# A change to a kernel

A Trainium2 kernel in raw Bass. Each change is traced through the code before it is run; then its result is given, and at the end why.

## The inputs

From the reference program:

~~~python
D_MODEL = 1024
BATCH = 1
SEQ = 512
DEPTH = 1
D_MIX = D_MODEL
CONV_CH = D_MIX // 2
CONV_WIDTH = 31
FOX_HEADS = 8
FOX_HEAD_DIM = 64
FOX_WIDTH = FOX_HEADS * FOX_HEAD_DIM
Q_BLOCK = 128
N_MEM = 256
MEM_HEADS = 4
MEM_HEAD_DIM = 128
MEM_INNER = MEM_HEADS * MEM_HEAD_DIM
D_FF = 4 * D_MODEL
EPS = 1e-6
NEG_INF = -1e30
IN_COLS = 2 * CONV_CH + 3 * FOX_WIDTH + FOX_HEADS
DEPTH_2 = 2
N_MIXERS = 2
N_MLA_LAYERS = (DEPTH_2 + 1) // N_MIXERS
N_HYENA_LAYERS = DEPTH_2 // N_MIXERS
MLA_HEADS = 8
QK_NOPE_DIM = 128
QK_ROPE_DIM = 64
V_HEAD_DIM = 128
Q_LORA_RANK = 384
KV_LORA_RANK = 256
MLA_IN_DIM = Q_LORA_RANK + KV_LORA_RANK + QK_ROPE_DIM
ROPE_THETA = 10000.0
HYENA_ORDER = 2
HYENA_EMB_DIM = 33
HYENA_FILTER_WIDTH = 64
HYENA_FAST_DECAY = 0.3
HYENA_SLOW_DECAY = 1.5
HYENA_TARGET = 1e-2
SHORT_CONV_WIDTH = 3
D_FF_2 = 2816
FFN_CONV_WIDTH = 3
NORM_EPS = 1e-5
RMS_EPS = 1e-6
DEEPNORM_ALPHA = (2.0 * DEPTH_2) ** 0.25
DEEPNORM_BETA = (8.0 * DEPTH_2) ** -0.25
def setup_inputs(seed=0):
    out = dict(first_inputs(seed))
    for name, value in second_inputs(seed + 1).items():
        if name != "x":
            out[name + "_2"] = value
    return out
def setup_inputs(seed=0):
    import zlib
    import numpy as np
    out = dict(_drawn_inputs(seed))
    spreads = {}
    factors = {'mla_g_q_2': 8.0,
     'mla_g_kv_2': 8.0,
     'hy_freq_2': 4.566,
     'hy_d_bias_2': 4.884,
     'ln1_b_2': 2.675}
    for name, (base, spread) in spreads.items():
        noise = np.random.default_rng([zlib.crc32(name.encode()), seed]).standard_normal(out[name].shape)
        drawn = base * np.exp(spread * noise) if base else spread * noise
        out[name] = __import__('jax').numpy.asarray(drawn.astype(out[name].dtype))
    for name, factor in factors.items():
        out[name] = (out[name] * factor).astype(out[name].dtype)
    return out
~~~

## The kernel

This version passes the check below. Parts that the changes do not touch are left out, as marked.

~~~python
from contextlib import ExitStack
import numpy as np
import concourse.bass as bass
from concourse import mybir
F = mybir.dt.float32
R = mybir.dt.float32r
I32 = mybir.dt.int32
ALU = mybir.AluOpType
ACT = mybir.ActivationFunctionType
AX = mybir.AxisListType.X
S = 512
D = 1024
# ... lines 13 to 37 left out
CHUNKS = [
# ... lines 39 to 42 left out
    *[("w_mq", i, 2048) for i in range(2)], *[("w_mo", i, 2048) for i in range(2)],
    *[("w_up", i, 2048) for i in range(16)], *[("w_down", i, 2048) for i in range(16)],
    *[("mla_in", i, 2048) for i in range(3)],
# ... lines 46 to 55 left out
CH = {}
# ... lines 57 to 59 left out
THIRD = {CH["w_mv"][1]: (64, 72), CH["w_mq"][0]: (32, 40), CH["w_up"][1]: (72, 80), CH["mla_in"][1]: (48, 80),
         CH["mla_o"][-1] + 2: (60, 68), CH["hy_o"][-1] + 2: (60, 68), CH["down2_0"][-1] + 2: (76, 84)}
PIECES = {CH["w_mq"][1], CH["w_mo"][0], *THIRD}
# ... lines 63 to 66 left out
    def then_inc(self, sem, n):
        return self
QUIET = Quiet()
class Values:
# ... lines 71 to 79 left out
    def now(self, sem):
        return sem, self.count.get(id(sem), 0)
    def at(self, *name):
        if not self.final:
            return None, 0
        return self.value[name]
# ... lines 86 to 88 left out
    def wait_ge(self, sem, value):
        if self.eng is None or self.passed.get(id(sem), 0) >= value:
            return
        self.eng.wait_ge(sem, value)
        self.passed[id(sem)] = value
# ... lines 94 to 141 left out
        self.n, self.order, self.slot, self.before = n, [], {}, {}
# ... lines 143 to 145 left out
        self.before[name] = self.order[k - self.n] if k >= self.n else None
# ... lines 147 to 195 left out
def build(nc, t):
# ... lines 197 to 202 left out
    with es:
        psum = [es.enter_context(nc.psum_tensor(f"ps{i}", [128, 512], F)) for i in range(8)]
        acc, act_tile, dve_tile, pool_tile = sem("acc"), sem("act_tile"), sem("dve_tile"), sem("pool_tile")
# ... lines 206 to 216 left out
        V = Values()
        up, at, now = V.up, V.at, V.now
# ... lines 219 to 289 left out
        Y1 = sb("Y1", A + 101, [128, 8, 512])
# ... lines 291 to 337 left out
        def bank(*group):
            return psum[bank_of[group]]
# ... lines 340 to 358 left out
        def tensor_program(pe):
# ... lines 360 to 387 left out
            def column_sum(parts, nb=4, first=0):
                for group, ap, need, freed, done in parts:
                    ps = bank(*group) if group in begun else open_bank(*group, hold=True)
                    pe.wait_ge(*at(*need))
                    for b in range(nb):
                        ins = pe.mm(ps[:, b:b + 1], ap[:, blk(first + b)], ONE[:, 0:1], group not in begun and b == 0,
                                    done is not None, shared=True)
                    begun.add(group)
                    if freed and done:
                        ins.then_inc(*up(acc, ("tf", *freed), done))
                    elif freed:
                        ins.then_inc(*up(acc, ("tf", *freed)))
                    elif done:
                        ins.then_inc(*up(acc, done))
                    if done:
                        close(*group)
# ... lines 404 to 531 left out
            column_sum([(("xcol",), DG, ("xacc", 7), None, ("xcol",))])
# ... lines 533 to 626 left out
            for h in range(8):
# ... lines 628 to 632 left out
                if h == 6:
                    column_sum([(("cq2",), CO2[:, 0, :], ("c2acc", 3), None, ("cq2",))])
# ... lines 635 to 639 left out
                if h == 5:
# ... lines 641 to 643 left out
                    column_sum([(("ms",), MSQ[:, 0, :], ("msum", 1), None, ("ms",))], nb=2)
# ... lines 645 to 649 left out
            def post(s, name):
                reserve("yp", s)
                close("yp", s)
                column_sum([(("ys", s), DG, ("yacc", s, 5), None, None),
# ... lines 654 to 661 left out
                for b in range(2):
                    for k in range(4):
                        kk = 4 * c + k
                        ins = pe.mm3(vb[b][:], HMH[kk][:, blk(b)], HML[:, kk, blk(b)], wh[:, 512 * k:512 * k + 512],
                                     wl[:, 512 * k:512 * k + 512], kk == 0, kk == 7)
                    if c == 1:
                        ins.then_inc(*up(acc, ("mv", b), *[("w_used", n)] * b))
                if c == 0:
                    ins.then_inc(*up(acc, ("w_used", n)))
            def mem_q(n):
                w = CH["w_mq"][1]
                wh, wl = chunk(w)
                ps = open_bank("mq", n)
                for k in range(8):
                    col = (2 * k + n % 2) * 128
                    pe.wait_ge(*at("hn", 1, k))
                    ins = pe.mm3(ps[:], wh[:, col:col + 128], wl[:, col:col + 128], *feat(k), k == 0, k == 7)
                ins.then_inc(*up(acc, ("mq", n), *[("w_used", w)] * (n % 2)))
            def mem_s(h):
                for i in range(4):
                    c = 256 * (i % 2)
                    if c == 0:
                        ps = open_bank("ms_", h, i // 2)
                    pe.wait_ge(*at("qm", h))
                    pe.wait_ge(*at("km", h))
                    ins = pe.mm3(ps[:, c:c + 256], QMH[:, h, blk(i)], QML[:, h, blk(i)], KMH[:, h, :], KML[:, h, :],
                                 True, True)
                    if c:
                        ins.then_inc(*up(acc, ("ms_", h, i // 2)))
            def mem_t(h):
                for j in range(2):
                    ps = open_bank("mt", h, j)
                    for i in range(4):
                        pe.wait_ge(*at("mp", h, i))
                        ins = pe.turn(ps[:, blk(i)], PM[h % 2][:, i, blk(j)], IDT[:])
                    ins.then_inc(*up(acc, ("mt", h, j)))
            def mem_pv(h):
                ps = open_bank("mo", h)
                for j in range(2):
                    pe.wait_ge(*at("pm", h, j))
                    pe.wait_ge(*at("vm", j))
                    ins = pe.mm3(ps[:], VMH[:, j, blk(h)], VML[:, j, blk(h)], PMH[h % 2][:, j, :], PML[h % 2][:, j, :],
                                 j == 0, j == 1)
                ins.then_inc(*up(acc, ("mo", h)))
            wh, wl = chunk(CH["w_mq"][0])
            ps = [open_bank("mq", n, hold=True) for n in range(2)]
            for k in range(8):
                for n in range(2):
                    col = (2 * k + n) * 128
                    pe.wait_ge(*at("hn", 1, k))
                    ins = pe.mm3(ps[n][:], wh[:, col:col + 128], wl[:, col:col + 128], *feat(k), k == 0, k == 7)
# ... lines 713 to 732 stand in the diff
            def after_up(n):
                if n == 2:
                    column_sum([(("st", 2), Y2[:, 0, :], ("hacc", 2, 7), None, ("st", 2))])
                if n == 3:
                    spread("rs", 2, slot=4)
            gemm("up", CH["w_up"], 8, 2, feat, lambda k: ("hn", 2, k), after_up)
            def down(group, chunks, after):
                ps = [open_bank(group, m) for m in range(8)]
                def step(m, k, kk, wh, wl):
                    col = kk * 1024 + 128 * m
                    pe.wait_ge(*at(group, "in", k))
                    return pe.mm3(ps[m][:], wh[:, col:col + 128], wl[:, col:col + 128], MRH[k % 5][:], MRL[k % 5][:],
                                  k == 0, k == 2 * len(chunks) - 1)
                for c, n in enumerate(chunks[:-1]):
                    wh, wl = chunk(n)
                    for kk in range(2):
                        k = 2 * c + kk
                        for m in range(8):
                            ins = step(m, k, kk, wh, wl)
                        ins.then_inc(*up(acc, (group, "used", k), *[("w_used", n)] * kk))
                wh, wl = chunk(chunks[-1])
                for m in range(8):
                    for kk in range(2):
                        ins = step(m, 2 * len(chunks) - 2 + kk, kk, wh, wl)
                    ins.then_inc(*up(acc, (group, m), *[("w_used", chunks[-1])] * (m == 7)))
                    if after:
                        after(m)
            down("dn", CH["w_down"], None)
            post(3, "y3")
            def swap(*group, src, need):
                ps = open_bank(*group)
                pe.wait_ge(*at("swap"))
                pe.wait_ge(*at(*need))
                pe.mm(ps[:], SWAP[:], src, True, True).then_inc(*up(acc, group))
            def within_in(n, k):
                if (n, k) == (4, 3):
                    column_sum([(("cqs",), DG, ("cqadd", 1), None, None),
                                (("cqs",), tmp("cq", 2), ("cqsq", 2), ("cq", 2), ("cqs",))])
                if (n, k) == (5, 0):
                    spread("nq", slot=12)
            gemm("mi", CH["mla_in"], 8, 2, feat, lambda k: ("hn", 3, k), within=within_in)
            swap("kx", src=KRS[:], need=("krs",))
            column_sum([(("cvs",), tmp("cq", n), ("cqsq", n), ("cq", n), ("cvs",) if n == 4 else None)
                        for n in (3, 4)])
            def mla_uq(p):
                n = CH["uq"][p]
                wh, wl = chunk(n)
                for m in range(3):
                    ps = open_bank("uq", p, m)
                    for k in range(3):
                        col = (k * 3 + m) * 128
# ... lines 784 to 864 left out
            def mean_sums(d, k, c=None):
                for h in (None,) if d % 2 else (0, 1) if c is None else (c,):
                    ds = ("ds", d, h)
                    column_sum([(ds, X[:, k, :], ("cx", d, k, *piece(c)), None, ds if k == 7 else None)],
                               4 if h is None else 2, 2 * (h or 0))
            def square_sums(d, c, *tiles):
                dq = ("dq", d, c)
                for k in tiles:
                    if k == 5:
                        column_sum([(dq, DG, ("qacc", d, 5), None, None)], 4 if c is None else 2, 2 * (c or 0))
                    else:
                        column_sum([(dq, tmp("dc", d, k), ("dcq", d, k, *piece(c)), None if c == 0 else ("dc", d, k),
# ... lines 877 to 973 left out
        def scalar_program(act):
            done = [0]
            def weights(n):
                while done[0] <= min(n, len(CHUNKS) - 1):
                    i = done[0]
                    done[0] += 1
                    cols, s = CHUNKS[i][2], i % 2
                    act.wait_ge(*at("w_land", i))
                    if i >= 2 and i not in THIRD:
                        act.wait_ge(*at("w_used", i - 2))
                    act.copy(place(i)[0][:, 0:cols], W32[s][:, 0:cols]).then_inc(*up(w_high, ("w_high", i)))
            def out(*names):
                return up(act_tile, *names)
# ... lines 987 to 1093 left out
            act.wait_ge(*now(act_tile))
            act.act(e1, e1, ACT.Exp, -1.0).then_inc(*out())
            act.wait_ge(*now(act_tile))
# ... lines 1097 to 1106 left out
            act.wait_ge(*now(act_tile))
# ... lines 1108 to 1173 left out
            for h in range(8):
# ... lines 1175 to 1185 left out
                if h == 7:
                    for j in range(4):
# ... lines 1188 to 1190 left out
                        act.wait_ge(*now(act_tile))
                        high(HH[:, j, :], CO[:, j, :], ("cat", j))
                    mem_k_high(0)
                    weights(CH["w_out"][0])
                    fox_high(7)
                qk_high(h + 4)
                if h == 4:
                    act.wait_ge(*at("mem"))
                    act.act(MSQ[:], MX[:], ACT.Square, ROOT_D).then_inc(*out(("msq",)))
                if h == 5:
                    for j in range(4):
                        act.wait_ge(*at("xc", j))
                        act.act(CO2[:, j, :], CO[:, j, :], ACT.Square, 512.0 ** -0.5).then_inc(*out(("csq", j)))
                    root(("ms",), 24, "eps6", 2)
                    weights(13)
                if h == 6:
                    for k in range(8):
                        act.wait_ge(*at("mnt", k))
                        act.wait_ge(*at("fo", 6))
                        high(HMH[k], tmp("mn", k)[:, 0:256], ("hm", k))
            mem_k_high(1)
            def y_out(s, name, Y, group, n, *need):
                act.wait_ge(*at(group, n))
                for x in need:
                    act.wait_ge(*at(*x))
                act.copy(Y[:, n, :], bank(group, n)[:]).then_inc(*out(("y", s, n)))
                act.wait_ge(*at("tf", *ring.before[name, n]))
                act.act(tmp(name, n)[:], bank(group, n)[:], ACT.Square, ROOT_D).then_inc(
                    *out(("ysq", s, n), ("free", group, n)))
            def post(s, Y, g2, *need):
                for k in range(8):
                    act.wait_ge(*at("xr", s, k))
                    for x in need:
                        act.wait_ge(*at(*x))
                    if k and g2 is None:
                        high(HH[:, k, :], X[:, k, :], ("hn", s, k))
                    elif k:
                        act.act(HH[:, k, :], X[:, k, :], ACT.Identity, par(g2, k)).then_inc(*out(("hn", s, k, "hi")))
                    if g2 is not None:
                        act.act(Y[:, k, :], X[:, k, :], ACT.Square, ROOT_D).then_inc(*out(("hsq", s, k)))
            roots_next()
            for c, n in enumerate(CH["w_out"]):
                weights(n + 1)
                for m in range(2):
                    y_out(1, "y1", Y1, "wo", 2 * c + m, ("fo", 7))
                    if (c, m) == (3, 0):
                        weights(CH["w_mv"][1])
            root(("ys", 1), 8, "eps6")
            act.wait_ge(*at("wo", 7))
            weights(CH["w_mq"][0])
            post(1, Y1, "g_mem_pre", ("wo", 7))
            act.wait_ge(*at("mv", 1))
            for b in range(2):
# ... lines 1244 to 1251 stand in the diff
                slot = 32 * (h % 2) + 160
                for i in range(4):
                    if h >= 2:
                        act.wait_ge(*at("mt", h - 2, 1))
                    act.wait_ge(*at("max", "ms_", h))
                    act.act(PM[h % 2][:, i, :], bank("ms_", h, i // 2)[:, 256 * (i % 2):256 * (i % 2) + 256], ACT.Exp,
                            SM[:, 20 + i:21 + i], SM[:, slot + i:slot + i + 1], SM[:, slot + 4 + i:slot + 5 + i]).then_inc(
                        *out(("exp", "ms_", h, i), *[("free", "ms_", h, i // 2)] * (i % 2)))
            def mem_norm(h):
                for i in range(2):
                    s, p = 32 * (h % 2) + 168 + i, PM[h % 2][:, i, :]
                    act.wait_ge(*at("rcp", "ms_", h))
                    act.act(p, p, ACT.Identity, SM[:, s:s + 1]).then_inc(*out(("mp", h, i)))
            def mem_turned(h):
                for j in range(2):
                    act.wait_ge(*at("mt", h, j))
                    if h >= 2:
                        act.wait_ge(*at("mo", h - 2))
                    high(PMH[h % 2][:, j, :], bank("mt", h, j)[:], ("pm", h, j))
# ... lines 1271 to 1296 stand in the diff
                weights(n + 1)
                for m in range(4):
                    y_out(2, "y2", Y2, "wm", 4 * c + m, ("mo", 3))
                    if (c, m) == (1, 0):
                        weights(CH["w_up"][1])
            root(("ys", 2), 8, "eps6")
            post(2, Y2, "g_mlp_pre", ("mq", 3))
            def down_high(group, k, *need):
                act.wait_ge(*at(group, "mid", k))
                for x in need:
                    act.wait_ge(*at(*x))
                if k >= 5:
                    act.wait_ge(*at(group, "used", k - 5))
                high(MRH[k % 5][:], MID[:, k, :], (group, "in", k))
            def down(group, chunks, total, evac):
                for c, n in enumerate(chunks[:-1]):
                    if 2 * c + 3 < total:
                        down_high(group, 2 * c + 3)
                    weights(n + 1)
                    if 2 * c + 4 < total:
                        down_high(group, 2 * c + 4)
                weights(chunks[-1] + (2 if chunks[-1] + 2 in THIRD else 1))
                for m in range(8):
                    evac(m)
            for c, n in enumerate(CH["w_up"]):
                weights(n + 1)
                if c == 1:
                    root(("st", 2), 0, "eps6")
                    scale_out(2)
                for k in {13: (0,), 14: (1, 2)}.get(c, ()):
                    down_high("dn", k)
# ... lines 1328 to 1333 stand in the diff
            act.wait_ge(*now(act_tile))
            act.act(CS[:], AN2[:], ACT.Sin, -1.0, par("halfpi")).then_inc(*out(("cosine",)))
            roots_next()
            def q_high(n):
                act.wait_ge(*at("nqt", n))
                high(CQH[:, n, :], tmp("nq", n)[:], ("cqn", n))
            for c, n in enumerate(CH["mla_in"]):
                weights(n + 1)
                for m in (2 * c, 2 * c + 1):
                    i = m - 1
                    act.wait_ge(*at("mi", m))
                    if m:
                        for k in range(8):
                            act.wait_ge(*at("xr", 3, k))
                        act.copy(CQF[:, i, :], bank("mi", m)[:]).then_inc(*out(("cqf", i)))
                        act.wait_ge(*at("tf", *ring.before["cq", i]))
                        act.act(tmp("cq", i)[:], bank("mi", m)[:], ACT.Square, (384.0 if i < 3 else 256.0) ** -0.5).then_inc(
                            *out(("cqsq", i), ("free", "mi", m)))
                    else:
                        act.wait_ge(*at("angle"))
                        act.copy(KRS[:], bank("mi", 0)[:]).then_inc(*out(("krs",)))
                    if m == 3:
                        root(("cqs",), 8, "eps6")
                    if m == 4:
                        q_high(0)
                        q_high(1)
            q_high(2)
            weights(CH["uq"][0])
            root(("cvs",), 16, "eps6")
            act.wait_ge(*at("rkt"))
            high(KRH[:], AN2[:], ("kr",))
            weights(CH["uq"][0] + 1)
            def query(p):
                act.wait_ge(*at("uq", p, 2))
                if p:
                    act.wait_ge(*at("qx", p - 1))
                act.copy(QRS[:], bank("uq", p, 2)[:]).then_inc(*out(("qrs", p)))
            def nope(p):
                weights(CH["uq"][p] + 1)
                for m in range(2):
                    act.wait_ge(*at("uq", p, m))
                    if p:
                        act.wait_ge(*at("ls", 2 * p - 1, 3))
                    else:
                        act.wait_ge(*at("nqt", 2))
                    high(QNH[:, m, :], bank("uq", p, m)[:], ("qn", p, m))
            def rotated(p):
                act.wait_ge(*at("rqt", p))
                for m in range(2):
                    hd = slice(64 * m, 64 * m + 64)
                    high(QR[m][hd, :], tmp("rq", p)[hd, :], ("qr", p, m))
            query(0)
# ... lines 1386 to 1575 left out
        def vector_program(dve):
            taps = [0]
            def out(*names):
                return up(dve_tile, *names)
            def weights(n):
                cols, s = CHUNKS[n][2], n % 2
                h = cols // 2
                dve.wait_ge(*at("w_high", n))
                dve.low(WL[s][:, h:cols], W32[s][:, h:cols], WH[s][:, h:cols]).then_inc(*up(w_low2, ("w_low2", n)))
# ... lines 1585 to 1596 left out
            def reduce_angle(arg, P, *names):
                kq = TMP[4][0:P, :]
                dve.wait_ge(*now(dve_tile))
                dve.ts(kq, arg, 1.0 / TWO_PI, MAGIC, ALU.mult, ALU.add).then_inc(*out())
                dve.wait_ge(*now(dve_tile))
                dve.ts(kq, kq, MAGIC, None, ALU.subtract).then_inc(*out())
                for c in (C1, C2, C3):
                    dve.wait_ge(*now(dve_tile))
                    dve.stt(arg, kq, -c, arg, ALU.mult, ALU.add).then_inc(*out())
                dve.wait_ge(*now(dve_tile))
                dve.ts(arg, arg, PI_IN, -PI_IN, ALU.min, ALU.max).then_inc(*out(*names))
            def layer(l):
                for c in range(2):
                    p = slice(256 * c, 256 * c + 256)
                    arg, kq = bank("mlp", l, c)[0:64, 0:256], TMP[4][0:64, p]
                    dve.wait_ge(*now(dve_tile))
                    dve.wait_ge(*at("mlp", l, c))
                    dve.ts(arg, arg, SM[0:64, 192 + l:193 + l], SM[0:64, 196:197], ALU.add, ALU.mult).then_inc(*out())
                    dve.wait_ge(*now(dve_tile))
                    dve.ts(kq, arg, MAGIC, None, ALU.add).then_inc(*out())
                    dve.wait_ge(*now(dve_tile))
# ... lines 1618 to 1698 left out
            dve.wait_ge(*now(dve_tile))
# ... lines 1700 to 1762 left out
            def maximum(group, nk, scale, slot):
# ... lines 1764 to 1767 left out
                dve.wait_ge(*now(dve_tile))
# ... lines 1769 to 1772 left out
            def fox_max(h):
                s = 32 * (h % 2) + 160
                for i in range(4):
                    dve.wait_ge(*at("fs", h, max(i, 1)))
                    dve.rmax(SM[:, s + i:s + i + 1], logits(h, i)).then_inc(*out())
                    if i:
                        mx = SM[:, s + (0 if i == 1 else i):s + i + 1]
                        dve.wait_ge(*now(dve_tile))
# ... lines 1781 to 1812 left out
                    for j in range(4):
                        low(HL[:, j, :], CO[:, j, :], HH[:, j, :], ("cat", j))
                    mem_k_low(0)
                    weights(CH["w_out"][0])
                fox_low(h)
                qk_out(h + 4)
                if h == 4:
                    convolve(200, 3)
                if h == 5:
                    dve.wait_ge(*at("cmu"))
                    for j in range(4):
                        dve.stt(CO[:, j, :], bank("cmu")[:], -1.0 / 512, CO[:, j, :], ALU.mult, ALU.add).then_inc(
                            *out(("xc", j), *[("free", "cmu")] * (j == 3)))
                    inverse(("ms",), 24, [("col", "mr")], 2)
                if h == 6:
                    dve.wait_ge(*at("crs"))
                    for j in range(4):
                        dve.tt(CO[:, j, :], CO[:, j, :], bank("crs")[:], ALU.mult).then_inc(
                            *out(("xn_", j), *[("free", "crs")] * (j == 3)))
                    dve.wait_ge(*at("mrs"))
                    for k in range(8):
                        vacant("mn", k)
                        dve.stt(tmp("mn", k)[:, 0:256], MX[:, k, :], par("g_memkv", k), RS[:, 0:256], ALU.mult,
                                ALU.mult).then_inc(*out(("mnt", k)))
            mem_k_low(1)
            def post(s, Y, g, g2):
                inverse(("ys", s), 8, [("col", "rps", s)])
                dve.wait_ge(*at("free", *earlier["yp", s]))
                for k in range(10):
                    if k < 8:
                        yn = Y[:, k, :] if k > 1 else bank("yp", s)[:]
                        dve.wait_ge(*at("rps", s))
                        dve.wait_ge(*at("y", s, k))
                        if k == 1:
                            dve.wait_ge(*at("xr", s, 0))
                        dve.stt(yn, Y[:, k, :], par(g, k), bank("rps", s)[:], ALU.mult, ALU.mult).then_inc(
                            *out(("yn", s, k), *[("free", "rps", s)] * (k == 7)))
                    if k < 2:
                        dve.wait_ge(*at("yn", s, k))
                        dve.tt(X[:, k, :], X[:, k, :], yn, ALU.add).then_inc(
                            *out(("xr", s, k), *[("free", "yp", s)] * k))
                    if k == 0:
                        dve.wait_ge(*at("xr", s, 0))
                        if g2 is None:
                            dve.cast(HH[:, 0, :], X[:, 0, :]).then_inc(*out(("hn", s, 0, "hi")))
                        else:
                            dve.ts(HH[:, 0, :], X[:, 0, :], par(g2), None, ALU.mult).then_inc(*out(("hn", s, 0, "hi")))
                    if k == 0 or k > 2:
                        j = max(k - 2, 0)
                        dve.wait_ge(*at("hn", s, j, "hi"))
                        if g2 is None:
                            dve.low(HL[:, j, :], X[:, j, :], HH[:, j, :]).then_inc(*out(("hn", s, j)))
# ... lines 1865 to 1872 stand in the diff
                    dve.tt(Y[:, 0, :], Y[:, 0, :], Y[:, k, :], ALU.add).then_inc(*out(("hacc", s, k)))
# ... lines 1874 to 1890 stand in the diff
                for i in (2, 3):
                    p = PM[h % 2][:, i, :]
                    dve.ts(p, p, SM[:, s + 8 + i:s + 9 + i], None, ALU.mult).then_inc(*out(("mp", h, i)))
            def mem_low(h):
                for j in range(2):
                    low(PML[h % 2][:, j, :], bank("mt", h, j)[:], PMH[h % 2][:, j, :], ("pm", h, j),
                        ("free", "mt", h, j))
            def mem_out(h):
# ... lines 1899 to 1921 stand in the diff
            def down_low(group, k):
                low(MRL[k % 5][:], MID[:, k, :], MRH[k % 5][:], (group, "in", k))
            inverse(("st", 2), 0, [("col", "rs", 2)])
            for n in range(32):
                dve.wait_ge(*at("up", n))
                dve.wait_ge(*at("rscale", 2))
                vacant("up", n)
                tm = tmp("up", n)
                dve.tt(tm[:], bank("up", n)[:], RS[:], ALU.mult).then_inc(*out(("free", "up", n)))
                dve.wait_ge(*now(dve_tile))
                dve.stt(MID[:, n, :], tm[:], 0.0, tm[:], ALU.max, ALU.mult).then_inc(
                    *out(("dn", "mid", n), ("tf", "up", n)))
                if 27 <= n < 30:
                    down_low("dn", n - 27)
            for k in range(3, 32):
                down_low("dn", k)
            post(3, Y3, "g_mlp_post", None)
            dve.wait_ge(*at("pos"))
            dve.cast(ANG[:], POSI[:]).then_inc(*out())
            dve.wait_ge(*now(dve_tile))
            dve.ts(ANG[:], ANG[:], par("inv"), None, ALU.mult).then_inc(*out())
            reduce_angle(ANG[:], 128, ("angle",))
            dve.wait_ge(*at("sine"))
            dve.ts(SN[:], SN[:], par("sgn"), None, ALU.mult).then_inc(*out(("tab",)))
            def normed(name, group, k, src, g, hi, lo, ready, last):
                dve.wait_ge(*at(group))
                vacant(name, k)
                dve.stt(tmp(name, k)[:], src, par(g, k), bank(group)[:], ALU.mult, ALU.mult).then_inc(
                    *out((name + "t", k), *[("free", group)] * last))
                if k:
                    low_part(name, k - 1, ready)
                if last:
                    low_part(name, k, ready)
            def low_part(name, k, ready):
                hi, lo = (CQH, CQL) if name == "nq" else (CVH, CVL)
                low(lo[:, k, :], tmp(name, k)[:], hi[:, k, :], (ready, k), ("tf", name, k))
            dve.wait_ge(*at("cosine"))
            dve.wait_ge(*at("krs"))
            dve.tt(AN2[:], bank("mi", 0)[:], CS[:], ALU.mult).then_inc(*out(("free", "mi", 0)))
            inverse(("cqs",), 8, [("col", "nq")])
            for k in range(3):
                dve.wait_ge(*at("cqf", k))
                normed("nq", "nq", k, CQF[:, k, :], "g_q", CQH[:, k, :], CQL[:, k, :], "cqn", k == 2)
            def rope(plain, copied, swapped, dst, name):
                x = bank(*swapped)[:]
                if plain:
                    dve.wait_ge(*at(*copied))
                    dve.tt(dst, bank(*plain)[:], CS[:], ALU.mult).then_inc(*out(("free", *plain)))
                dve.wait_ge(*at(*swapped))
                dve.tt(x, x, SN[:], ALU.mult).then_inc(*out())
                dve.wait_ge(*now(dve_tile))
                dve.tt(dst, dst, x, ALU.add).then_inc(*out(name, ("free", *swapped)))
# ... lines 1974 to 1998 left out
            def mla_max(h):
                slot = 32 * (h % 2) + 160
                for i in range(4):
# ... lines 2002 to 2004 left out
                    dve.wait_ge(*now(dve_tile))
# ... lines 2006 to 2054 left out
            def moments(d, c):
# ... lines 2056 to 2060 left out
                dve.wait_ge(*now(dve_tile))
                dve.tt(sq, mu, mu, ALU.mult).then_inc(*out())
                dve.wait_ge(*now(dve_tile))
# ... lines 2064 to 2151 left out
            def ffn(l):
                for n in range(44):
# ... lines 2154 to 2159 left out
                    dve.wait_ge(*now(dve_tile))
                    dve.stt(o, q[:, 1:513], par(cw, 3 * j + 1), o, ALU.mult, ALU.add).then_inc(*out())
                    dve.wait_ge(*now(dve_tile))
# ... lines 2163 to 2182 left out
            for n in range(24):
# ... lines 2184 to 2187 left out
                dve.wait_ge(*now(dve_tile))
                dve.stt(y[:], q[:, 1:513], par("w_short", 3 * n + 1), y[:], ALU.mult, ALU.add).then_inc(*out())
                dve.wait_ge(*now(dve_tile))
# ... lines 2191 to 2203 left out
            for o in range(2):
# ... lines 2205 to 2230 left out
                for m in range(8):
# ... lines 2232 to 2240 left out
                    dve.wait_ge(*now(dve_tile))
                    dve.tt(v1, v1, ps[:, 256:512], ALU.add).then_inc(*out())
                    dve.tt(v2, v2, ps[:, 256:512], ALU.subtract).then_inc(*out(("zv", o, m), ("free", "zi", o, m)))
                    if m % 2 == 0:
                        dve.wait_ge(*now(dve_tile))
# ... lines 2246 to 2263 left out
        def pool_program(pool):
            done = [0]
            def weights(n):
                while done[0] <= min(n, len(CHUNKS) - 1):
                    i = done[0]
                    done[0] += 1
                    cols, s = CHUNKS[i][2] // (2 if i in SHARED else 1), i % 2
                    pool.wait_ge(*at("w_high", i))
                    step = 512 if i in PIECES else cols
                    for q in range(0, cols, step):
                        p = slice(q, q + step)
                        ins = pool.low(place(i)[1][:, p], W32[s][:, p], place(i)[0][:, p])
                    ins.then_inc(*up(w_low, ("w_low", i)))
            def out(*names):
                return up(pool_tile, *names)
# ... lines 2279 to 2313 left out
                    if k > 1:
                        pool.wait_ge(*at(*name, k - 1))
                    pool.wait_ge(*at(*need, 0))
                    pool.wait_ge(*at(*need, k))
                    names = [("tf", *freed, i) for i in ((0, 1) if k == 1 else (k,))] if freed else []
                    pool.tt(dst, tile(0) if k == 1 else dst, tile(k), ALU.add).then_inc(*out((*name, k), *names))
            add_up(DG[:], lambda k: tmp("xs", k)[:], 7, ("xsq",), ("xacc",), ("xs",))
            weights(3)
            def gate(j):
                pool.wait_ge(*at("sig", j))
                pool.tt(tmp("sg", j)[:], tmp("sg", j)[:], RS[:], ALU.mult).then_inc(*out(("sgm", j)))
            gate(0)
            weights(4)
            gate(1)
            for k in range(28, 36):
                pool.wait_ge(*at("kd", k))
            pool.wait_ge(*at("f"))
            pool.fill(QA[:].bitcast(F), 1.0).then_inc(*out(("qa",)))
            pool.fill(KA[:].bitcast(F), 1.0).then_inc(*out(("ka",)))
            weights(5)
            gate(2)
            weights(6)
            gate(3)
            weights(12)
            pool.wait_ge(*at("msq"))
            for q in (4, 2, 1):
                pool.tt(MSQ[:, 0:q, :], MSQ[:, 0:q, :], MSQ[:, q:2 * q, :], ALU.add).then_inc(*out(("msum", q)))
                if q > 1:
                    pool.wait_ge(*at("msum", q))
            for j in range(1, 4):
                pool.wait_ge(*at("tap", j, 30))
                if j > 1:
                    pool.wait_ge(*at("cacc", j - 1))
                pool.tt(DG[:], CO[:, 0, :] if j == 1 else DG[:], CO[:, j, :], ALU.add).then_inc(*out(("cacc", j)))
            add_up(CO2[:, 0, :], lambda j: CO2[:, j, :], 3, ("csq",), ("c2acc",))
            weights(13)
            for k in range(8):
                pool.wait_ge(*at("hm", k, "hi"))
                pool.low(HML[:, k, :], tmp("mn", k)[:, 0:256], HMH[k]).then_inc(*out(("hm", k), ("tf", "mn", k)))
            def squares(s, name, start, end):
                add_up(DG[:], lambda n: tmp(name, n)[:], min(end, 5), ("ysq", s), ("yacc", s), (name,), start)
            def post(s, Y):
                for k in range(2, 8):
                    pool.wait_ge(*at("yn", s, k))
                    pool.tt(X[:, k, :], X[:, k, :], Y[:, k, :], ALU.add).then_inc(*out(("xr", s, k)))
            for c, n in enumerate(CH["w_out"]):
                weights(n + 1)
                squares(1, "y1", max(2 * c, 1), 2 * c + 1)
            weights(CH["w_mq"][0])
            post(1, Y1)
            for c, n in enumerate(CH["w_mo"]):
                weights(n + 1)
# ... lines 2366 to 2372 stand in the diff
            weights(CH["mla_in"][1] + 1)
            add_up(DG[:], lambda n: tmp("cq", n)[:], 1, ("cqsq",), ("cqadd",), ("cq",))
            def deep(d, start, end):
                add_up(DG[:], lambda k: tmp("dc", d, k)[:], min(end, 5), ("dcq", d), ("qacc", d), ("dc", d),
                       max(start, 1))
            def deep_norm(d, ahead):
                weights(ahead)
                for c in range(2):
                    p = tokens(c)
                    for k in POOL_LOW:
                        pool.wait_ge(*at("x1", d, k, *piece(c)))
                        pool.low(HL[:, k, p], X[:, k, p], HH[:, k, p]).then_inc(*out(("hn", 4 + d, k, *piece(c))))
            def deep_norm_whole(d, ahead):
                weights(ahead)
                for k in (1, 3, 4, 6):
                    pool.wait_ge(*at("hn", 4 + d, k, "hi"))
                    pool.low(HL[:, k, :], X[:, k, :], HH[:, k, :]).then_inc(*out(("hn", 4 + d, k)))
            def pads(l):
                pool.wait_ge(*at("rstd", 2 * l, 1))
                for q in PADB:
                    pool.fill(q[:, 0:1], 0.0)
                for q in PADB:
                    ins = pool.fill(q[:, 513:514], 0.0)
                ins.then_inc(*out(("pads", l)))
            for n, (start, end) in zip(CH["mla_o"], ((0, -1), (0, 0), (1, 4), (5, 7))):
                weights(n + 1)
                deep(0, start, end)
            deep_norm(0, CH["mla_o"][-1] + 2)
            pads(0)
            weights(CH["down2_0"][-1] + 1)
            deep(1, 0, 7)
            deep_norm_whole(1, CH["down2_0"][-1] + 2)
            pool.wait_ge(*at("rstd", 1, None))
            for q in PADH:
                pool.fill(q[:, 0:1], 0.0)
            for q in PADH:
                ins = pool.fill(q[:, 513:514], 0.0)
            ins.then_inc(*out(("hpads",)))
            def z_turn(o, j, *need):
                a, b, tm = VG[0][:, j, 0:256], VG[0][:, j, 256:512], tmp("zt", o, j)
                pool.wait_ge(*at(*need))
                pool.wait_ge(*at("tf", *ring.before["zt", o, j]))
                pool.tt(tm[:, 0:256], a, b, ALU.add)
                pool.tt(tm[:, 256:512], a, b, ALU.subtract).then_inc(*out(("zs", o, j)))
            for c, n in enumerate(CH["hy_in"]):
                weights(n + 1)
                for i in (2 * c, 2 * c + 1):
                    if 10 <= i < 18:
                        z_turn(0, i - 10, "hyu", i - 10)
            for o in range(2):
                weights(CH["dft_z"][o] + 1)
                for m in range(4):
# ... lines 2425 to 2444 left out
            for n, (start, end) in zip(CH["hy_o"], ((0, -1), (0, 0), (1, 4), (5, 7))):
                weights(n + 1)
                deep(2, start, end)
# ... lines 2448 to 2463 left out
            def weights(*chunks):
                for n in chunks:
                    name, i, cols = CHUNKS[n]
                    if n >= 2:
                        sp.wait_ge(*at("w_high", n - 2))
                        sp.wait_ge(*at("w_low", n - 2))
                        if n - 2 in SHARED:
                            sp.wait_ge(*at("w_low2", n - 2))
                    sp.dma(W32[n % 2][:, 0:cols], t[name][i]).then_inc(*up(w_land[n % 2], ("w_land", n), by=16))
# ... lines 2473 to 2602 left out
def layout(v):
# ... lines 2604 to 2623 left out
    o["w_mq"] = cut(v["w_mq"][0], 8, 2)
    o["w_mo"] = cut(v["w_mo"][0], 4, 4)
    o["w_up"] = cut(v["w_up"][0], 8, 2)
    o["w_down"] = rows(v["w_down"][0], 2)
    mi = v["mla_w_in_2"][0]
    kr = mi[:, 640:704]
    o["mla_in"] = cut(np.concatenate([kr, kr, mi[:, 0:640]], 1), 8, 2)
# ... lines 2631 to 2731 left out
~~~

## The check

Each version is built for the chip and then run in the instruction-level simulator with its race detector on. The run must end, and the outputs must be finite and agree with the reference within bounds. A version can fail by a data race, a semaphore race, a deadlock, NaN or inf, wrong values, a read of memory that it has not written, or a refusal by the build. The simulator fills memory that was never written with NaN and refuses most reads of bytes that still belong to an earlier tile.

## Change 1, to the kernel above

~~~diff
--- before.py
+++ after.py
@@ -713,20 +713,20 @@
             ins.then_inc(*up(acc, ("mq", 0), ("mq", 1), ("w_used", CH["w_mq"][0])))
             for n in range(2):
                 close("mq", n)
-            column_sum([(("st", 1), Y1[:, 0, :], ("hacc", 1, 7), None, ("st", 1))])
             mem_s(0)
             mem_q(2)
             mem_s(1)
+            column_sum([(("st", 1), Y1[:, 0, :], ("hacc", 1, 7), None, ("st", 1))])
+            mem_q(3)
+            mem_s(2)
             mem_t(0)
-            mem_s(2)
-            mem_q(3)
             mem_t(1)
+            mem_s(3)
             mem_pv(0)
-            mem_s(3)
             mem_t(2)
             mem_pv(1)
+            mem_t(3)
             mem_pv(2)
-            mem_t(3)
             mem_pv(3)
             gemm("wm", CH["w_mo"], 4, 4, lambda k: (OMH[:, k, :], OML[:, k, :]), lambda k: ("om", k))
             post(2, "y2")
@@ -1244,8 +1244,6 @@
                 act.wait_ge(*at("mv", b))
                 high(VMH[:, b, :], bank("mv", b)[:], ("vm", b))
             def mq_high(n):
-                if n % 2 == 0:
-                    weights(CH["w_mq"][n // 2] + 1)
                 act.wait_ge(*at("mq", n))
                 high(QMH[:, n, :], bank("mq", n)[:], ("qm", n))
             def mem_exp(h):
@@ -1271,26 +1269,28 @@
             def mem_out(h):
                 act.wait_ge(*at("mo", h))
                 high(OMH[:, h, :], bank("mo", h)[:], ("om", h))
+            weights(CH["w_mq"][1])
             mq_high(0)
             mq_high(1)
+            weights(CH["w_mo"][0])
+            mq_high(2)
             root(("st", 1), 0, "eps6")
             mem_exp(0)
             mem_norm(0)
-            mq_high(2)
             mem_exp(1)
+            mq_high(3)
+            mem_norm(1)
             mem_turned(0)
-            mem_norm(1)
             mem_exp(2)
-            mq_high(3)
+            mem_turned(1)
             mem_norm(2)
-            mem_turned(1)
+            mem_exp(3)
             mem_out(0)
-            mem_exp(3)
             mem_turned(2)
             mem_norm(3)
             mem_out(1)
+            mem_turned(3)
             mem_out(2)
-            mem_turned(3)
             mem_out(3)
             roots_next()
             for c, n in enumerate(CH["w_mo"]):
@@ -1328,6 +1328,7 @@
             down("dn", CH["w_down"], 32, lambda m: y_out(3, "y3", Y3, "dn", m, ("dn", 0)))
             root(("ys", 3), 8, "eps6")
             post(3, Y3, None, ("up", 31))
+            weights(CH["mla_in"][2])
             act.wait_ge(*at("angle"))
             act.act(SN[:], ANG[:], ACT.Sin).then_inc(*out(("sine",)))
             act.act(AN2[:], ANG[:], ACT.Abs).then_inc(*out())
@@ -1865,8 +1866,8 @@
                         else:
                             dve.stt(HL[:, j, :], X[:, j, :], par(g2, j), HH[:, j, :].bitcast(F), ALU.mult,
                                     ALU.subtract).then_inc(*out(("hn", s, j)))
-            def add_squares(s, Y):
-                for k in range(1, 8):
+            def add_squares(s, Y, start=1, end=7):
+                for k in range(start, end + 1):
                     dve.wait_ge(*at("hsq", s, k))
                     if k > 1:
                         dve.wait_ge(*now(dve_tile))
@@ -1874,17 +1875,22 @@
             post(1, Y1, "g_mix_post", "g_mem_pre")
             for b in range(2):
                 low(VML[:, b, :], bank("mv", b)[:], VMH[:, b, :], ("vm", b), ("free", "mv", b))
-            add_squares(1, Y1)
+            add_squares(1, Y1, 1, 2)
             def mq_out(n):
                 low(QML[:, n, :], bank("mq", n)[:], QMH[:, n, :], ("qm", n), ("free", "mq", n))
-            def mem_soft(h):
+            def mem_max(h):
                 s = 32 * (h % 2) + 160
                 for b in range(2):
                     dve.wait_ge(*at("ms_", h, b))
                     dve.rmax(SM[:, s + 2 * b:s + 2 * b + 2],
-                             bank("ms_", h, b)[:].rearrange("p (a c) -> p a c", a=2)).then_inc(*out())
-                dve.wait_ge(*now(dve_tile))
+                             bank("ms_", h, b)[:].rearrange("p (a c) -> p a c", a=2)).then_inc(*out(("mmax", h)))
+            def mem_scale(h):
+                s = 32 * (h % 2) + 160
+                dve.wait_ge(*at("mmax", h))
+                dve.wait_ge(*at("mscale"))
                 dve.tt(SM[:, s:s + 4], SM[:, s:s + 4], SM[:, 24:28], ALU.mult).then_inc(*out(("max", "ms_", h)))
+            def mem_rcp(h):
+                s = 32 * (h % 2) + 160
                 dve.wait_ge(*at("exp", "ms_", h, 3))
                 dve.recip(SM[:, s + 8:s + 12], SM[:, s + 4:s + 8]).then_inc(*out(("rcp", "ms_", h)))
                 dve.wait_ge(*at("rcp", "ms_", h))
@@ -1899,23 +1905,32 @@
                 low(OML[:, h, :], bank("mo", h)[:], OMH[:, h, :], ("om", h), ("free", "mo", h))
             mq_out(0)
             mq_out(1)
+            add_squares(1, Y1, 3, 7)
+            mem_max(0)
+            mq_out(2)
+            mem_max(1)
             inverse(("st", 1), 0, [("rs1",)])
             dve.wait_ge(*at("rs1"))
             dve.ts(SM[:, 24:28], SM[:, 4:8], -MEM_SCALE, None, ALU.mult).then_inc(*out())
             dve.ts(SM[:, 20:24], SM[:, 4:8], MEM_SCALE, None, ALU.mult).then_inc(*out(("mscale",)))
-            mem_soft(0)
-            mq_out(2)
-            mem_soft(1)
+            mem_scale(0)
+            mem_scale(1)
+            mem_rcp(0)
+            mem_rcp(1)
+            mq_out(3)
+            mem_max(2)
+            mem_scale(2)
             mem_low(0)
-            mem_soft(2)
-            mq_out(3)
+            mem_max(3)
+            mem_scale(3)
+            mem_rcp(2)
             mem_low(1)
+            mem_rcp(3)
             mem_out(0)
-            mem_soft(3)
             mem_low(2)
             mem_out(1)
+            mem_low(3)
             mem_out(2)
-            mem_low(3)
             mem_out(3)
             post(2, Y2, "g_mem_post", "g_mlp_pre")
             add_squares(2, Y2)
@@ -2366,7 +2381,6 @@
                 squares(2, "y2", max(4 * c, 1), 4 * c + 3)
             weights(CH["w_mo"][-1] + 2)
             post(2, Y2)
-            weights(CH["w_down"][-1] + 1)
             squares(3, "y3", 1, 5)
             weights(CH["w_down"][-1] + 2)
             post(3, Y3)
~~~

### Trace

1. Hunks in the diff's order.
- PE: `column_sum` for `("st", 1)` moves behind `mem_s(1)`. `mem_q(3)`, `mem_s(2)`, `mem_s(3)` and `mem_t(3)` move earlier, which changes the order of bank opening.
- ACT `mq_high`: the inner `weights` call goes.
- ACT main order: explicit `weights(CH["w_mq"][1])` and `weights(CH["w_mo"][0])`; `mq_high(2)` and `mq_high(3)` earlier; turned, exp and out reordered.
- ACT tail: new `weights(CH["mla_in"][2])` after `post(3, ...)`.
- DVE `add_squares`: gains `start` and `end`, and is called for 1..2 and then 3..7.
- DVE `mem_soft` splits into `mem_max`, `mem_scale` and `mem_rcp`, with a new name `("mmax", h)`; SM columns 160..171 and 192..203.
- DVE main order: rearranged.
- Pool: `weights(CH["w_down"][-1] + 1)` goes from before `squares(3, "y3", 1, 5)`.

2. Does the split of the squares lose an order? The first call does k = 1, 2 and the second k = 3..7. At k = 3 the guard `if k > 1: dve.wait_ge(*now(dve_tile))` covers the write of `Y[:, 0, :]` at k = 2. The names `("hacc", 1, k)` stay, and PE waits for `("hacc", 1, 7)`. The sum is complete before it is read.

3. SM slots. h = 0 and h = 2 share 160..171. `mem_max(2)` overwrites 160..163, which exp(0) reads as bias. DVE issues `mem_rcp(0)` first, and that waits for `at("exp", "ms_", 0, 3)`; so the readers are finished. For h = 3 (192..195), `mem_rcp(1)` comes before `mem_max(3)` in the same way. The reciprocal at 168..171 for h = 2 waits for exp(2,3), which follows `mem_norm(0)` on ACT's strict FIFO and its same counter. Sums at 164..167 are rewritten by exp(2) only after `("max","ms_",2)`, issued after recip(0) was awaited. No overlap here.

4. `("mmax", h)` is raised twice, for b = 0 and b = 1. Does `mem_scale` wait for the second? `Values.up` is left out; if the last count is kept, both are covered. The printed lines do not settle more. The scale operand SM[24:28] is covered by the wait for `mscale`, raised by the later of the two `ts`. ACT's read of SM[20:24] follows `max`, which follows `mscale`.

5. Can the new attention order block? `open_bank` is left out, so a first-closed, first-reused order is taken as a model only. PE: mq0, mq1, ms0, mq2, ms1, st1, mq3, ms2, mt0, mt1, ms3, mo0. st1 needs hacc 7, which DVE reaches after `mq_out(1)`; ACT gives that after `mq_high(1)`. ACT `root(("st",1))` then needs st1, and `mq_high(2)` ahead of it needs mq2, issued before st1 on PE. DVE `mem_rcp(1)` needs exp(1,3), which ACT issues before `mq_high(3)`. `mem_max(3)` needs ms3, and qm 3 comes from `mq_out(3)` earlier on DVE. `mem_turned(3)` waits for mo 1, whose matmuls PE issues ahead of mt3. No cycle in this part.

6. PM and PMH reuse: exp(2) writes PM[0] after `at("mt", 0, 1)`; `mem_turned(2)` waits for `("mo", 0)`. Both guards remain, and DVE's low half follows the high half's name.

7. ACT weights. `weights(CH["w_mo"][0])` waits for `("w_used", CH["w_mq"][0])`, raised with mq 0 and mq 1, already issued on PE. `weights(CH["mla_in"][2])` waits for `w_used` of mla_in[0], raised by the mi gemm's chunk 0. Its inputs `("hn", 3, k)` come from DVE and ACT work that precedes or is independent of this wait, so ACT itself does not close a loop at that point.

8. The Pool removal: which chunks did that call convert? `weights(n)` on Pool runs `done[0]` up to n. `weights(CH["w_mo"][-1] + 2)` is the last call before it. By CHUNKS, w_up follows w_mo, so it ends at w_up[1]. The removed call went on through w_up[2..15], w_down[0..15] and mla_in[0]. Now the next Pool work is `post(2, Y2)`, then `squares(3, "y3", 1, 5)`, and only then `weights(CH["w_down"][-1] + 2)`, which holds w_up[2] onward. Who else raises `("w_low", w_up[2])`? The only printed increment under that name is Pool's `ins.then_inc(*up(w_low, ("w_low", i)))`; DVE's `weights` raises `w_low2`.

9. What does squares(3) wait for? It calls `add_up` with need `("ysq", 3)`: `pool.wait_ge(*at(*need, 0))` and `at(*need, k)`. The name `("ysq", 3, 0)` is raised by ACT's `y_out(3, "y3", Y3, "dn", m, ...)`, after `act.wait_ge(*at(group, n))` on `("dn", 0)`. That name is raised by PE in the last w_down chunk.

10. Can w_down ever arrive? On SP, `weights` for chunk n has `sp.wait_ge(*at("w_low", n - 2))` before the DMA. For w_up[4], n - 2 is w_up[2], whose `w_low` Pool has not issued. So w_up[4] is never loaded; ACT's `act.wait_ge(*at("w_land", i))` for w_up[4] never passes. `w_high` for it is missing, the up gemm cannot finish, MID is incomplete, and no `("dn", 0)` appears. Thus Pool waits for ysq 3, ACT waits for w_land, SP waits for w_low of w_up[2], and Pool's producer stands behind its own wait. Pool's stream is in program order, so the later call cannot overtake it. `chunk` on PE is left out, but the loop closes through SP alone.

11. Could `post(2, Y2)` or `squares(2, ...)` supply the missing lows? They only do `tt` adds on X and DG. Does a semaphore count from another increment satisfy `w_low`? The `w_low` counter only rises in Pool's `weights`, so the value cannot be reached.

12. Weighing: the attention reordering holds under the model of step 5; the doubled name `mmax` is an open but small risk. The Pool removal forms a cycle on every schedule: Pool (ysq 3) → ACT/PE (dn) → SP (w_low of w_up[2]) → Pool. The forecast is a deadlock in the MLP's up phase.

Verdict before the run: it deadlocks (chance of passing: 3 in 100).

### Result

The version deadlocked.

~~~text
DeadlockException: Deadlock detected!
simulate(): machine quiescent with 17 timeline(s) still parked — deadlock:
  core 0 I-1121: parked on SemWait { wait: SyncWait { sync_type: semaphore, id: 101, ant_name: Some("act_tile"), wait_mode: sem_ge_imm, wait_value: Some(393), wait_reg: None }, receive_overhead_ns: 8 }
  core 0 I-2463: parked on SemWait { wait: SyncWait { sync_type: semaphore, id: 107, ant_name: Some("w_land0"), wait_mode: sem_ge_imm, wait_value: Some(240), wait_reg: None }, receive_overhead_ns: 4 }
  core 0 I-431: parked on SemWait { wait: SyncWait { sync_type: semaphore, id: 105, ant_name: Some("w_low"), wait_mode: sem_ge_imm, wait_value: Some(27), wait_reg: None }, receive_overhead_ns: 0 }
  core 0 I-4928: parked on SemWait { wait: SyncWait { sync_type: semaphore, id: 100, ant_name: Some("acc"), wait_mode: sem_ge_imm, wait_value: Some(222), wait_reg: None }, receive_overhead_ns: 7 }
[cut]
~~~

## Trying a fix

Steps 8 to 10 found it. Only Pool raises `w_low`: `w_low` 27 means chunk 26, w_up[2]; `w_land0` 240 is 15 even loads, chunk 28, w_up[4]. Pool must convert through mla_in[0] before `squares(3, ...)`, so its call returns there. The message is cut.

~~~diff
--- before.py
+++ after.py
@@ -2382,4 +2382,5 @@
             weights(CH["w_mo"][-1] + 2)
             post(2, Y2)
+            weights(CH["w_down"][-1] + 1)
             squares(3, "y3", 1, 5)
             weights(CH["w_down"][-1] + 2)
~~~

Pool again raises `w_low` for w_up[2] through mla_in[0] before waiting for `("ysq", 3, 0)`, so SP can load every later chunk. ACT's wait for w_up[4] shows that it had passed the reordered attention. The remaining risk is its early `weights(CH["mla_in"][2])`: it needs PE's first mi chunk, whose inputs do not need the sine behind that call. A hidden race or a left-out bank rule could still fail the run. Chance of passing: 88 in 100.

The patched version passed the check.

The passing run confirms the cause and the whole patched version in the simulator (it was not run on a chip); no attention hunk ran alone. The patch cures the cycle but takes back the Pool hunk and orders one chunk more than needed. "Pool must convert through mla_in[0]" is false: by the printed lines w_down[-1] suffices. "SP can load every later chunk" is also false: this call opens loads only through mla_in[2].

## Why change 1 failed

The deciding rule, from the code and the message, is that a producer placed behind a wait on its own consumers never runs. Before the change, Pool's `weights(CH["w_down"][-1] + 1)` stood ahead of `squares(3, "y3", 1, 5)`, so program order put every low that the down phase needs before the wait. A chip would be harmed: the Trainium skill's page on debugging hangs names unsatisfiable semaphore waits as a cause of hangs.

The trace in hindsight. Steps 8 to 10 decided it. Step 4 rested on the left-out `Values.up`, and step 5 on a modelled `open_bank`; step 10 noted that `chunk` is left out, without needing it. The patched version keeps the doubled `mmax` name and the whole attention reordering and passes, so in the simulator both doubts are settled as harmless there. The same holds for the ACT call `weights(CH["mla_in"][2])` of step 7.

To carry over. When a change removes or moves a call that converts weight chunks up to an index, list the chunks left unconverted at each wait that the engine meets before it converts them, and check whether that wait depends on any of them, through the engines that use them or through the loader's buffer-reuse waits.
